# A change to a kernel

A Trainium2 kernel in Tile. Each change is traced through the code before it is run; then its result is given, and at the end why.

## The inputs

From the reference program:

~~~python
D_MODEL = 1024
BATCH = 1
SEQ = 2048
DEPTH = 1
DEC_BATCH = 8
DEC_SEQ = 8
PAST_LEN = 2048
PAGE_SIZE = 128
H_RET = D_MODEL // 256
DK_RET = 128
DV_RET = 128
H_SB = D_MODEL // 128
D_SB = 64
RET_W = H_RET * DV_RET
SB_W = H_SB * D_SB
MIX_W = RET_W + SB_W
IN_W = 4 * RET_W + 3 * SB_W
D_FF = ((8 * D_MODEL // 3 + 127) // 128) * 128
CONV_W = 3
BLOCK = 128
ROPE_BASE = 10000.0
EPS = 1e-6
N_ADA = 6
SB_BIAS_INIT = -8.0
kernel_name = "hymba_retention_stickbreaking_convffn_step"
_drawn_inputs = setup_inputs
def setup_inputs(seed: int = 0) -> dict:
    key = jax.random.key(seed)
    ks = jax.random.split(key, 24)
    f32 = jnp.float32
    n_pages = PAST_LEN // PAGE_SIZE
    n_used = DEC_BATCH * n_pages
    n_phys = n_used + max(1, n_used // 4)
    def nrm(k, shape, s):
        return jax.random.normal(k, shape, f32) * s
    page_table = jax.random.permutation(ks[4], n_phys)[:n_used].reshape(DEC_BATCH, n_pages).astype(jnp.int32)
    return {
        'x_prompt': nrm(ks[0], (BATCH, SEQ, D_MODEL), 1.0),
        'x_sample': nrm(ks[1], (DEC_BATCH, DEC_SEQ, D_MODEL), 1.0),
        'cache_k_pages': nrm(ks[2], (DEPTH, n_phys, PAGE_SIZE, H_SB, D_SB), 1.0),
        'cache_v_pages': nrm(ks[3], (DEPTH, n_phys, PAGE_SIZE, H_SB, D_SB), 1.0),
        'page_table': page_table,
        'state_ret': nrm(ks[5], (DEPTH, DEC_BATCH, H_RET, DK_RET, DV_RET), 0.5),
        'state_conv': nrm(ks[6], (DEPTH, DEC_BATCH, CONV_W - 1, D_FF), 1.0),
        'c_prompt': nrm(ks[7], (BATCH, D_MODEL), 1.0),
        'c_sample': nrm(ks[8], (DEC_BATCH, D_MODEL), 1.0),
        'w_ada': nrm(ks[9], (DEPTH, D_MODEL, N_ADA * D_MODEL), 0.5 * D_MODEL ** -0.5),
        'b_ada': nrm(ks[10], (DEPTH, N_ADA * D_MODEL), 0.02),
        'norm_mix': 1.0 + nrm(ks[11], (DEPTH, D_MODEL), 0.02),
        'w_in': nrm(ks[12], (DEPTH, D_MODEL, IN_W), D_MODEL ** -0.5),
        'ret_gn': 1.0 + nrm(ks[13], (DEPTH, RET_W), 0.02),
        'sb_gn': 1.0 + nrm(ks[14], (DEPTH, SB_W), 0.02),
        'sb_bias': SB_BIAS_INIT + nrm(ks[23], (DEPTH, H_SB), 0.1),
        'w_out': nrm(ks[15], (DEPTH, MIX_W, D_MODEL), MIX_W ** -0.5),
        'norm_ffn': 1.0 + nrm(ks[16], (DEPTH, D_MODEL), 0.02),
        'w_up_gate': nrm(ks[17], (DEPTH, D_MODEL, D_FF), D_MODEL ** -0.5),
        'w_up_val': nrm(ks[18], (DEPTH, D_MODEL, D_FF), D_MODEL ** -0.5),
        'conv_w': nrm(ks[19], (DEPTH, CONV_W, D_FF), CONV_W ** -0.5),
        'conv_b': nrm(ks[20], (DEPTH, D_FF), 0.02),
        'w_down': nrm(ks[21], (DEPTH, D_FF, D_MODEL), D_FF ** -0.5),
        'norm_final': 1.0 + nrm(ks[22], (D_MODEL,), 0.02),
    }
def setup_inputs(seed=0):
    import zlib
    import numpy as np
    out = dict(_drawn_inputs(seed))
    spreads = {}
    factors = {'ret_gn': 8.0,
     'sb_gn': 8.0,
     'sb_bias': 7.2,
     'norm_ffn': 2.92,
     'conv_b': 8.0,
     'norm_final': 2.819}
    for name, (base, spread) in spreads.items():
        noise = np.random.default_rng([zlib.crc32(name.encode()), seed]).standard_normal(out[name].shape)
        drawn = base * np.exp(spread * noise) if base else spread * noise
        out[name] = __import__('jax').numpy.asarray(drawn.astype(out[name].dtype))
    for name, factor in factors.items():
        out[name] = (out[name] * factor).astype(out[name].dtype)
    return out
~~~

## The kernel

This version passes the check below. Parts that the changes do not touch are left out, as marked.

~~~python
import numpy as np
import concourse.bass as bass
from concourse import mybir
F32 = mybir.dt.float32
F32R = mybir.dt.float32r
I32 = mybir.dt.int32
AF = mybir.ActivationFunctionType
ALU = mybir.AluOpType
PSUM = bass.MemoryType.PSUM
DRAM = bass.MemoryType.DRAM
P = 128
D = 1024
KT = D // P
SEQ = 2048
NB = 4
TB = SEQ // NB
NT = TB // P
DB = 8
DS = 8
NS = DB * DS
HR = 4
HS = 8
DH = 64
IN_W = 3584
DFF = 2816
FT = DFF // P
PAST = 2048
PAGE = 128
NPG = PAST // PAGE
NPHYS = 160
EPS = 1e-6
SCALE = 0.125
RQ, RK, RV, RG, SQ, SK, SV = 0, 512, 1024, 1536, 2048, 2560, 3072
PARTS = [(0, 6), (6, 12), (12, 18), (18, 22)]
def _consts():
# ... lines 36 to 38 left out
    pos = np.concatenate([np.arange(SEQ), np.tile(PAST + np.arange(DS), DB)]).astype(f4)
# ... lines 40 to 46 left out
    def decays(c):
        idx = np.arange(c)
        diff = (idx[None, :] - idx[:, None]).astype(np.float64)
        qd = np.exp((idx + 1)[None, :] * lg[:, None])
        kd = np.exp((c - 1 - idx)[None, :] * lg[:, None])
        pre = np.where(diff[None] >= 0, np.exp(-(idx + 1)[None, :, None] * lg[:, None, None]), 0.0)
        return pre * dks, qd, kd * dks, np.exp(c * lg)
# ... lines 54 to 104 left out
ROT, CON, WHERE, CDS = _consts()
C_SMALL = WHERE["dect"][0]
class _Stream:
    def __init__(self, gen, total):
        self.gen, self.total, self.got, self.live = gen, float(total), 0.0, True
    def step(self):
        try:
            got = next(self.gen)
        except StopIteration:
            self.live = False
            return True
        if got is None:
            return False
        self.got += got
        return True
def _weave(streams, until=None):
    while any(s.live for s in streams) and (until is None or until.live):
        for s in sorted((s for s in streams if s.live), key=lambda s: s.got / s.total):
            if s.step():
                break
        else:
            raise RuntimeError("streams wait for each other")
def body(tc, I, O):
# ... lines 128 to 131 left out
    def T(pl, shape, dt, tag):
        count[0] += 1
        return pl.tile(shape, dt, tag=tag, name=f"{tag}_{count[0]}")
    def tt(eng, o, a, b, op):
        eng.tensor_tensor(o, a, b, op)
    def f(ap):
        return ap.bitcast(F32)
    def dma(eng, o, i):
        eng.dma_start(f(o) if o.dtype == F32R else o, f(i) if i.dtype == F32R else i)
    def ld(o, i):
        dma(sp, o, i)
    def sv(o, i):
        dma(sp, o, i)
    def split(hi, lo, src, eng=dve):
        act.copy(hi, src)
        tt(eng, lo, src, f(hi), ALU.subtract)
# ... lines 148 to 153 left out
    dram_cm = tc.tile_pool(name="dram", bufs=1, space=DRAM)
# ... lines 155 to 175 left out
    cp_cm = tc.tile_pool(name="con", bufs=1)
# ... lines 177 to 179 left out
    c9_cm = tc.tile_pool(name="c9", bufs=1, side="right")
# ... lines 181 to 186 left out
    def cc(n, p=P):
        o, w = WHERE[n]
        return con[:p, o : o + w]
    def load_c(pl, n, p=P):
        o, w = WHERE[n]
        t = T(pl, [p, w], F32, "c_" + n)
        ld(t, I["con"][:p, o : o + w])
        return t
    ident = cc("ident")
    coef = [T(cp, [P, KT, 9], F32, f"coef{i}") for i in range(4)]
    vecs = T(cp, [P, 108], F32, "vecs")
    carry = T(cp, [P, FT, 2], F32, "carry")
    pool.memset(carry, 0.0)
    scarry = T(cp, [P, FT, DB, 2], F32, "scarry")
    ahead, gnm, first_gates, first_in = {}, [], {}, {}
    TILES = [(i, i * P, P) for i in range(NT)]
    V_NM, V_NF, V_CW, V_CB, V_SG = 0, 8, 16, 82, 104
    sm_cm = tc.tile_pool(name="small", bufs=3)
    wraw_cm = tc.tile_pool(name="wraw", bufs=2)
    whl_cm = tc.tile_pool(name="whl", bufs=6)
    wraw, whl, small = wraw_cm.__enter__(), whl_cm.__enter__(), sm_cm.__enter__()
    act_cm = tc.tile_pool(name="act", bufs=1)
    actp = act_cm.__enter__()
    acts = [T(actp, [P, 4, 2, TB + NS], F32R, f"act{i}") for i in range(2)]
    def psum_pools(nd, nz, na):
        cms = [
            tc.tile_pool(name="psd", bufs=nd, space=PSUM, reuse_waits="tile"),
            tc.tile_pool(name="psz", bufs=nz, space=PSUM, reuse_waits="tile"),
        ]
        if na:
            cms.append(tc.tile_pool(name="psa", bufs=na, space=PSUM))
        return cms, [c.__enter__() for c in cms]
    ps_cms, (psd, psz, psa) = psum_pools(4, 3, 1)
    def pd():
        return T(psd, [P, 512], F32, "d")
    def pz():
        return T(psz, [P, 512], F32, "z")
    def w_split(src, a, b, eng=dve):
        hi = T(whl, [P, a * b], F32R, "whl").rearrange("p (a b) -> p a b", a=a)
        lo = T(whl, [P, a * b], F32R, "whl").rearrange("p (a b) -> p a b", a=a)
        split(hi, lo, src, eng)
        return hi, lo
    def w_fm(src, c0):
        raw = T(wraw, [P, 2048], F32, "raw").rearrange("p (a b) -> p a b", a=8)
        ld(raw, src[:, c0 : c0 + 256].rearrange("(k p) c -> p k c", p=P))
        for m in range(2):
            yield w_split(raw[:, :, m * P : (m + 1) * P], 8, P)
    def w_rows(src, r0, n, c0, pl=None):
        for r in range(r0, r0 + n, 4):
            m = min(4, r0 + n - r)
            raw = T(pl or wraw, [P, 2048], F32, "raw").rearrange("p (a b) -> p a b", a=4)
            ld(
                raw[:, :m],
                src[r * P : (r + m) * P, c0 : c0 + 512].rearrange("(k p) c -> p k c", p=P),
            )
            yield r - r0, raw[:, :m]
    def w_tm(src, r0, n, c0):
        for r, raw in w_rows(src, r0, n, c0):
            for q in range(0, raw.shape[1], 2):
                yield r + q, w_split(raw[:, q : q + 2], 2, 512)
    def mm3(ps, s, m, start, stop):
        (sh, sl), (mh, ml) = s, m
        pe.matmul(ps, sh, mh, start=start, stop=False)
        pe.matmul(ps, sh, ml, start=False, stop=False)
        pe.matmul(ps, sl, mh, start=False, stop=stop)
    def tok_mm(ps, x, w, start, stop):
        if isinstance(x, tuple):
            mm3(ps, x, w, start, stop)
        else:
            pe.matmul(ps, x, w[0], start=start, stop=False)
            pe.matmul(ps, x, w[1], start=False, stop=stop)
    def fold(ps, n, pl):
        if n == P:
            return ps
        s = T(pl, [P, 512], F32, "hf")[:n]
        act.copy(s, ps[n : 2 * n])
        tt(dve, s, ps[:n], s, ALU.add)
        return s
    def side_by_side(x):
        return x.rearrange("p c n -> p (c n)")
    def act_rows(k, tile, smp):
        i, o, n = tile
        if i == NT:
            return side_by_side(smp[:, k])
        return acts[k // 4][:, k % 4, 0, o : o + n], acts[k // 4][:, k % 4, 1, o : o + n]
    def chunks(t):
        return [(0, 512)] if t == 512 else [(0, 288), (288, 576)]
    def fm_banks(t):
        return [(pd() if c0 == 0 else pz(), c0, c1) for c0, c1 in chunks(t)]
    def fm_chunk(wt, acts, ps, c0, c1, ks=range(KT)):
        for k in ks:
            a = acts[k // 4][:, k % 4]
            mm3(ps, (wt[0][:, k, :], wt[1][:, k, :]), (a[:, 0, c0:c1], a[:, 1, c0:c1]), k == 0, k == KT - 1)
    def dense_fm(wt, acts, t):
        out = fm_banks(t)
        for k in range(KT):
            a = acts[k // 4][:, k % 4]
            for ps, c0, c1 in out:
                mm3(
                    ps[:, : c1 - c0], (wt[0][:, k, :], wt[1][:, k, :]), (a[:, 0, c0:c1], a[:, 1, c0:c1]),
                    k == 0, k == KT - 1,
                )
        return out
    def by_tile(tiles, k0, n):
        order = [(k, tile) for k in range(k0, k0 + 2) for tile in tiles]
        return sorted(order, key=lambda kt: kt[1]) if k0 == n - 2 else order
    def dense_pair(wts, acts, t, features=False):
        outs = [fm_banks(t) for _ in wts]
        for h in range(2):
            for wt, out in zip(wts, outs):
                if features:
                    for ps, c0, c1 in out:
                        fm_chunk(wt, acts, ps[:, : c1 - c0], c0, c1, range(h * 4, h * 4 + 4))
                elif t == 512:
                    fm_chunk(wt, acts, out[0][0][:, h * 256 : h * 256 + 256], h * 256, h * 256 + 256)
                else:
                    ps, c0, c1 = out[h]
                    fm_chunk(wt, acts, ps[:, : c1 - c0], c0, c1)
        return outs
    def fm_tiles(src, c0, acts, t, wts):
        if wts:
            yield from enumerate(dense_pair(wts, acts, t, t != 512))
        else:
            for m, wt in enumerate(w_fm(src, c0)):
                yield m, dense_fm(wt, acts, t)
    def rstd_of(ss, n, scale, p=P):
        t = T(small, [P, 8], F32, "rs_a")
        r = T(small, [P, 8], F32, "rs_b")
        pool.tensor_scalar(t[:p, :n], ss, scale, EPS, ALU.mult, ALU.add)
        tt(pool, r[:p, :n], t[:p, :n], nhalf[:p, :n], ALU.pow)
        return r
    def row_rstd(x, junks, p=P):
        ss = T(small, [P, 2], F32, "ss")
        for c, junk in enumerate(junks):
            act.activation(junk[:p, :512], x[:p, c * 512 : (c + 1) * 512], AF.Square, accum_out=ss[:p, c : c + 1])
        return rows_rstd(ss, p)
    def rows_rstd(ss, p=P):
        t = T(small, [P, 1], F32, "sst")
        tt(pool, t[:p], ss[:p, 0:1], ss[:p, 1:2], ALU.add)
        return rstd_of(t[:p], 1, 1.0 / D, p)
    def row_norm(x, out, junk, p=P):
        r = row_rstd(x, [junk[:, :512], junk[:, 512:]], p)
        act.activation(out[:p, :], x[:p, :], AF.Copy, scale=r[:p, 0:1])
    def half_features(x, o, n, kh, A, B, acts, hpool):
        ks = slice(kh * 4, kh * 4 + 4)
        ps = pz()
        for k in range(4):
            pe.transpose(
                ps[:, k * n : (k + 1) * n], x[:n, k * P : (k + 1) * P], ident[:n, :n]
            )
        h = T(hpool, [P, 512], F32, "hf")
        if n == P and kh == 0:
            v = lambda a: a[:, : 4 * n].rearrange("p (k t) -> p k t", k=4)
            cf = lambda a: a[:, ks, 0:1].to_broadcast([P, 4, n])
            tt(dve, v(h), v(ps), cf(A), ALU.mult)
            tt(dve, v(h), v(h), cf(B), ALU.add)
        elif n == P:
            for k in range(4):
                c = slice(k * P, (k + 1) * P)
                act.activation(
                    h[:, c], ps[:, c], AF.Identity, bias=B[:, 4 + k, 0:1], scale=A[:, 4 + k, 0:1]
                )
        else:
            for k in range(4):
                v = lambda a: a[:, k * n : (k + 1) * n].rearrange("p (b t) -> p b t", b=DB)
                cf = lambda a: a[:, kh * 4 + k, 1:9].unsqueeze(2).to_broadcast([P, DB, DS])
                tt(dve, v(h), v(ps), cf(A), ALU.mult)
                tt(dve, v(h), v(h), cf(B), ALU.add)
        hi, lo = acts[:, :, 0, o : o + n], acts[:, :, 1, o : o + n]
        src = h[:, : 4 * n].rearrange("p (k t) -> p k t", k=4)
        act.copy(hi, src)
        tt(pool if n == P and kh else dve, lo, src, f(hi), ALU.subtract)
    def to_features(xs, o, n, A, B, acts, hpool):
        for kh in range(2):
            half_features(xs[kh], o, n, kh, A, B, acts[kh], hpool)
    def sb_norm(o, n, pl, gain, tag):
        w = min(P, n)
        nt = n // w
        sq = T(pl, [P, n], F32, "sbsq")
        act.activation(sq, o, AF.Square)
        yield
        pm = pz()
        for t in range(nt):
            pe.matmul(pm[:w, 2 * t : 2 * t + 2], sq[:, t * w : (t + 1) * w], cc("bo2"), start=True, stop=True)
        ms = T(small, [P, 8], F32, "sbms")
        dve.tensor_copy(ms[:w, : 2 * nt], pm[:w, : 2 * nt])
        r = rstd_of(ms[:w, : 2 * nt], 2 * nt, 1.0 / DH, w)
        r4 = T(small, [P, 4, 4], F32, "sbr4")
        rh = T(small, [P, 8], F32R, "sbrh")
        rv = r[:w, : 2 * nt].rearrange("p (t a) -> p t a", a=2)
        rhv = rh[:w, : 2 * nt].rearrange("p (t a) -> p t a", a=2)
        pool.tensor_copy(rhv, rv)
        pool.tensor_copy(r4[:w, :nt, 0:2], f(rhv))
        tt(pool, r4[:w, :nt, 2:4], rv, f(rhv), ALU.subtract)
        yield
        pt = pz()
        for t in range(nt):
            pe.transpose(pt[:4, t * w : (t + 1) * w], r4[:w, t, :], ident[:w, :w])
        rt = T(pl, [P, n], F32R, "sbsq")[:4]
        act.copy(rt, pt[:4, :n])
        yield
        pb = pz()
        pe.matmul(pb[:, :n], sel4, rt, start=True, stop=True)
        out = T(pl, [P, n], F32, tag)
        dve.scalar_tensor_tensor(out, o, gain, pb[:, :n], ALU.mult, ALU.mult)
        return out
    def prep(pl, kp):
        sg = T(pl, [P, D], F32, "hj")[:9]
        act.activation(sg, c9, AF.Sigmoid)
        tt(dve, c9, c9, sg, ALU.mult)
        ps = pz()
        for k in range(KT):
            pe.transpose(ps[:, k * 16 : k * 16 + 9], c9[:, k * P : (k + 1) * P], ident[:9, :9])
        s18 = T(kp, [P, KT, 18], F32R, "s18")
        split(s18[:, :, 0:9], s18[:, :, 9:18], ps[:, : KT * 16].rearrange("p (k s) -> p k s", s=16)[:, :, 0:9])
        return s18
    def vectors(pl):
        rows = T(pl, [108, P], F32, "vrows")
        for nme, o, n in (
            ("norm_mix", V_NM, 8), ("norm_ffn", V_NF, 8), ("conv_w", V_CW, 66),
            ("conv_b", V_CB, 22), ("sb_gn", V_SG, 4),
        ):
            src = I[nme][0]
            if nme == "conv_w":
                src = src.rearrange("j (a p) -> (j a) p", p=P)
            else:
                src = src.rearrange("(a p) -> a p", p=P)
            ld(rows[o : o + n, :], src)
        ps = pz()
        pe.transpose(ps[:, :108], rows, ident[:108, :108])
        dve.tensor_copy(vecs, ps[:, :108])
    def state_rows(pl):
        ps = pz()
        for half in range(2):
            r = T(pl, [P, 2048], F32, "raw")[:16, : DFF // 2]
            ld(r, I["state_conv"][0].rearrange("b j d -> (b j) d")[:, half * (DFF // 2) : (half + 1) * (DFF // 2)])
            for q in range(FT // 2):
                i = half * (FT // 2) + q
                pe.transpose(ps[:, i * 16 : (i + 1) * 16], r[:, q * P : (q + 1) * P], ident[:16, :16])
        dve.tensor_copy(
            scarry, ps[:, : FT * 16].rearrange("p (i b j) -> p i b j", i=FT, b=DB)
        )
    def ada(pl, s18, js, first=None):
        for j in js:
            ar = T(pl, [P, 512], F32, "ar")[:19]
            if first is not None:
                ps = pd()
                for k0, raw in first.pop(j, None) or w_rows(I["w_ada"][0], 0, KT, j * 512, pl):
                    for q in range(0, 4, 2):
                        w = w_split(raw[:, q : q + 2], 2, 512)
                        for k in range(2):
                            for c in range(2):
                                n = k0 + q + k
                                pe.matmul(
                                    ps[:18, :], s18[:, n, :], w[c][:, k, :],
                                    start=n + c == 0, stop=n == KT - 1 and c == 1,
                                )
                    yield
                act.copy(ar[:18, :], ps[:18, :])
            else:
                for k0, raw in w_rows(I["w_ada"][0], 0, KT, j * 512):
                    ps = pz()
                    for q in range(0, 4, 2):
                        wt = w_split(raw[:, q : q + 2], 2, 512)
                        for k in range(2):
                            for c in range(2):
                                pe.matmul(
                                    ps[:18, :], s18[:, k0 + q + k, :], wt[c][:, k, :],
                                    start=q + k + c == 0, stop=q + k + c == 4,
                                )
                    if k0 == 0:
                        act.copy(ar[:18, :], ps[:18, :])
                    else:
                        tt(dve, ar[:18, :], ar[:18, :], ps[:18, :], ALU.add)
                    yield 1.8
            ld(ar[18:19, :], I["b_ada"][:, j * 512 : (j + 1) * 512])
            kind, half = divmod(j, 2)
            if kind in (2, 5):
                i = kind // 3
                for sel, dst, n in (("selp", gp_sc[i], P), ("sels", gs_sc[i], NS)):
                    p2 = pz()
                    pe.matmul(p2[:n, :], cc(sel, 19), ar, start=True, stop=True)
                    s = T(pl, [P, 512], F32, "hf")
                    dve.tensor_copy(s[:n, :], p2[:n, :])
                    sv(dst[:, half * 512 : (half + 1) * 512], s[:n, :])
            else:
                p2 = pz()
                for q in range(4):
                    pe.matmul(
                        p2[:, q * 16 : q * 16 + 9], ar[:, q * P : (q + 1) * P], cc("fold", 19),
                        start=True, stop=True,
                    )
                pv = p2[:, :64].rearrange("p (q s) -> p q s", s=16)[:, :, 0:9]
                ks = slice(half * 4, half * 4 + 4)
                if kind in (0, 3):
                    dve.tensor_copy(coef[1 + 2 * (kind // 3)][:, ks, :], pv)
                else:
                    v0 = V_NM if kind == 1 else V_NF
                    nv = vecs[:, v0 + half * 4 : v0 + half * 4 + 4]
                    dve.scalar_tensor_tensor(
                        coef[2 * (kind // 3)][:, ks, :], pv, 1.0,
                        nv.unsqueeze(2).to_broadcast([P, 4, 9]), ALU.add, ALU.mult,
                    )
            yield 0.9
    def raw_features(hp, xT):
        for i, o, n in TILES + [(NT, TB, NS)]:
            x = T(hp, [P, D], F32, "hx")
            ld(x[:n], xp[o : o + n, :] if i < NT else xs)
            junk = T(hp, [P, D], F32, "hj")
            r = row_rstd(x, [junk[:, :512], junk[:, 512:]], n)
            dve.tensor_scalar(x[:n], x[:n], r[:n, 0:1], None, ALU.mult)
            for kh in range(2):
                ps = pz()
                for k in range(4):
                    pe.transpose(
                        ps[:, k * n : (k + 1) * n], x[:n, (kh * 4 + k) * P : (kh * 4 + k + 1) * P], ident[:n, :n]
                    )
                src = ps[:, : 4 * n].rearrange("p (k t) -> p k t", k=4)
                (act.copy if kh else dve.tensor_copy)(xT[:, kh * 4 : kh * 4 + 4, o : o + n], src)
            yield
    def modulate(xT, A, B, acts, ks):
        for k in ks:
            x = xT[:, k, :]
            if k % 2:
                act.activation(x[:, :TB], x[:, :TB], AF.Identity, bias=B[:, k, 0:1], scale=A[:, k, 0:1])
            else:
                dve.tensor_scalar(x[:, :TB], x[:, :TB], A[:, k, 0:1], B[:, k, 0:1], ALU.mult, ALU.add)
            v = x[:, TB:].rearrange("p (b t) -> p b t", b=DB)
            for c, op in ((A, ALU.mult), (B, ALU.add)):
                tt(pool, v, v, c[:, k, 1:9].unsqueeze(2).to_broadcast([P, DB, DS]), op)
            hi, lo = acts[k // 4][:, k % 4, 0, :], acts[k // 4][:, k % 4, 1, :]
            act.copy(hi, x)
            tt(pool if k % 2 else dve, lo, x, f(hi), ALU.subtract)
    def in_rows(g, ip, i):
        x = T(ip, [P, D], F32, "vst" if i == 2 else "xt")
        ld(x, xp[g * TB + i * P : g * TB + (i + 1) * P, :])
        r = row_rstd(x, [T(ip, [P, 512], F32, "hf") for _ in range(2)])
        act.activation(x, x, AF.Copy, scale=r[:, 0:1])
        return x[:, :512], x[:, 512:]
    def in_block(g, ip, smp):
        samp = g == 0
        t = TB + (NS if samp else 0)
        rt = T(ip, [P, 2, t], F32, "rot")
        ld(rt[:, :, :TB], I["rot"][:, :, g * TB : (g + 1) * TB].rearrange("c p t -> p c t"))
        if samp:
            ld(rt[:, :, TB:], I["rot"][:, :, SEQ:].rearrange("c p t -> p c t"))
        tiles = TILES + ([(NT, TB, NS)] if samp else [])
        if g:
# ... lines 535 to 537 left out
        def put(dst, dst_s, st):
            sv(dst.rearrange("c p t -> p c t"), st[:, :, :TB])
            if samp:
                sv(dst_s.rearrange("c p t -> p c t"), st[:, :, TB:])
# ... lines 542 to 601 left out
        def fin_rv(i, n, ps):
            s = T(ip, [P, 512], F32, "hf")
            act.copy(s[:n], ps[:n])
            sv(rv_sc[g][i] if i < NT else rvs_sc, s[:n])
        def fin_rg(i, n, ps):
            s = T(ip, [P, 512], F32, "hf")
            act.activation(s[:n], ps[:n], AF.Sigmoid)
            tt(dve, s[:n], ps[:n], s[:n], ALU.mult)
            tt(pool, s[:n], s[:n], gnm[0][:n], ALU.mult)
            sv(rg_sc[g][i] if i < NT else rgs_sc, s[:n])
        def ret_qk():
            for j2 in range(2):
                for col, sc, ss in ((RQ, rq_sc, rqs_sc), (RK, rk_sc, rks_sc)):
                    for m, outs in fm_tiles(w_in, col + j2 * 256, acts, t, first_in.pop((g, j2, col), None)):
                        h = 2 * j2 + m
                        o = T(ip, [P, t], F32, "kf")
                        for ps, c0, c1 in outs:
# ... lines 619 to 621 left out
                            act.copy(sw[64:128, :n], ps[0:64, :n])
                            tt(dve, o[:, c0:c1], ps[:, :n], rt[:, 0, c0:c1], ALU.mult)
                            tt(pool, sw[:, :n], sw[:, :n], rt[:, 1, c0:c1], ALU.mult)
                            tt(dve, o[:, c0:c1], o[:, c0:c1], sw[:, :n], ALU.add)
                        sv(sc[g][h], o[:, :TB])
# ... lines 627 to 629 left out
        def next_weights():
            col = RQ if g + 1 == NB - 1 else SQ
            first_in[g + 1, 0, col] = list(w_fm(w_in, col))
        def look_ahead():
            if g + 1 < NB:
                for i in range(3):
                    ahead[(g + 1, i)] = in_rows(g + 1, ip, i)
        def stick():
            yield from sb_qk()
            if g == NB - 1:
                look_ahead()
            yield from token_major(SV, fin_v)
            done.add(("in", g))
        def retn():
            yield from ret_qk()
            yield from token_major(RV, fin_rv)
            if g < NB - 1:
                look_ahead()
            yield from token_major(RG, fin_rg, next_weights if g < NB - 1 else None)
            done.add(("ret", g))
        if g == NB - 1:
            yield from retn()
            yield from stick()
        else:
            yield from stick()
            yield from retn()
    def decode(dp):
        pt32 = T(dp, [1, DB * NPG], I32, "ptab")
# ... lines 658 to 678 left out
        def page(src, b, n, tag):
            i = b * NPG + n
            if len(loads) < 8:
                r = sp.value_load(pt32[0:1, i : i + 1], min_val=0, max_val=NPHYS - 1)
            else:
                with tc.issue_after(loads[-8].ins):
                    r = sp.value_load(pt32[0:1, i : i + 1], min_val=0, max_val=NPHYS - 1)
            t = T(dp, [P, 512], F32, tag)
            loads.append(sp.dma_start(t, src[bass.ds(r, 1)].rearrange("a p d -> (a p) d")))
            return t
# ... lines 689 to 765 left out
        def v_load(pr, bi, n):
            b = 2 * pr + bi
            vh = vhs[pr, bi, n] = T(dp, [P, 2, 512], F32R, "vhl")
            if n == NPG:
                ld(vh[:DS], vs_sc[:, b * DS : (b + 1) * DS, :].rearrange("c p d -> p c d"))
            else:
                split(vh[:, 0], vh[:, 1], page(pages_v, b, n, "page"))
# ... lines 773 to 785 left out
        def v_out(b):
            tm = vhs.pop(b)
            ps = pz()
            for j in range(4):
                pe.matmul(ps[:, j * DS : (j + 1) * DS], tm[:, j * P : (j + 1) * P], cc("gsum"), start=True, stop=True)
            dve.tensor_copy(oT[:, :, b * DS : (b + 1) * DS], ps[:, : 4 * DS].rearrange("p (j t) -> p j t", j=4))
# ... lines 792 to 794 left out
        def v_step():
            if nv >= 2 and vs[nv - 2][2] == 0:
                v_out(2 * vs[nv - 2][0] + vs[nv - 2][1])
            if 1 <= nv <= len(vs):
                v_mm(*vs[nv - 1])
            if nv < len(vs):
                v_load(*vs[nv])
# ... lines 802 to 822 left out
        for j in range(4):
            m = yield from steps(sb_norm(oT[:, j, :], NS, dp, vecs[:, V_SG + j : V_SG + j + 1], "dm"), 0.2)
            mh = T(dp, [P, 2, NS], F32R, "dmh")
            split(mh[:, 0], mh[:, 1], m)
            sv(mixs_sc[4 + j], mh)
        done.add("decode")
    def group_norm(ps, gg, qd, pl, n):
        mv = T(pl, [P, HR, 2], F32, "mv")
        for h in range(HR):
            st = T(pl, [P, 6], F32, "bst")
            dve.bn_stats(st[:n], ps[:n, h * P : (h + 1) * P])
            dve.bn_aggr(mv[:n, h, :], st[:n])
        va = T(pl, [P, HR], F32, "va")
        tt(pool, va[:n], mv[:n, :, 1], qd, ALU.mult)
        tt(pool, va[:n], va[:n], qd, ALU.mult)
        r = rstd_of(va[:n], HR, 1.0, n)
        tt(pool, r[:n, :HR], r[:n, :HR], qd, ALU.mult)
        nm = T(pl, [P, HR], F32, "nm")
        tt(pool, nm[:n], mv[:n, :, 0], r[:n, :HR], ALU.mult)
        pool.tensor_scalar(nm[:n], nm[:n], -1.0, None, ALU.mult)
        on = T(pl, [P, 512], F32, "on")
        for h in range(HR):
            act.activation(
# ... lines 846 to 849 left out
        return on
    def ret_out(on, n, pl, dst):
        pt = pz()
        for h in range(HR):
            pe.transpose(pt[:, h * n : (h + 1) * n], on[:n, h * P : (h + 1) * P], ident[:n, :n])
        pv = pt[:, : HR * n].rearrange("p (h t) -> p h t", h=HR)
        for h2 in range(0, HR, 2):
            mh = T(pl, [P, 2, 2, n], F32R, "rmh")
            split(mh[:, :, 0, :], mh[:, :, 1, :], pv[:, h2 : h2 + 2])
            for h in range(2):
                sv(dst(h2 + h), mh[:, h])
    def retention(rp):
        dect = load_c(rp, "dect")
        S = [None]
# ... lines 864 to 910 left out
        def third(c):
            g, i = divmod(c, NT)
            ret_out(st.pop(c), P, rp, lambda h: mix_sc[g][h][:, :, i * P : (i + 1) * P])
            if i == NT - 1:
                done.add(("rdone", g))
        total = NB * NT
        for t in range(total + 3):
            if t >= 3:
                third(t - 3)
                yield 0.5
            if 1 <= t <= total:
                second(t - 1)
                yield 2.6
            if t < total:
                while ("ret", t // NT) not in done:
                    yield None
                first(t)
                yield 1.3
        sv(O["ret_state_prompt"].rearrange("h k v -> k h v"), S[0].rearrange("p (h v) -> p h v", h=HR))
    def retention_sample(rp):
        decs = load_c(rp, "decs", NS)
        while ("ret", 0) not in done:
            yield None
        v = T(rp, [P, 512], F32, "rv")
        ld(v[:NS], rvs_sc)
        gg = T(rp, [P, 512], F32, "rg")
        ld(gg[:NS], rgs_sc)
        po = T(psa, [P, 512], F32, "acc")
        for h in range(HR):
            hs = slice(h * P, (h + 1) * P)
            qT = T(rp, [P, NS], F32, "sqT")
            ld(qT, rqs_sc[h])
            kT = T(rp, [P, NS], F32, "skT")
            ld(kT, rks_sc[h])
            S = [T(rp, [P, 4, P], F32, "rmh") for _ in range(2)]
            for half in range(2):
                ld(S[half], I["state_ret"][0, half * 4 : half * 4 + 4, h].rearrange("b k v -> k b v"))
            ps = pz()
            pe.matmul(ps[:NS, :NS], kT, qT, start=True, stop=True)
            sc = T(rp, [NS, NS], F32, "ssc")
            tt(dve, sc, ps[:NS, :NS], decs[:, h * NS : (h + 1) * NS], ALU.mult)
            ps = pz()
            pe.transpose(ps[:NS, :P], kT, ident)
            km = T(rp, [NS, P], F32, "skm")
            dve.tensor_scalar(km, ps[:NS, :P], cc("kdecs", NS)[:, h : h + 1], None, ALU.mult)
            qz = T(rp, [P, DB * (NS + DS)], F32, "km")
            pool.memset(qz, 0.0)
            pool.tensor_copy(
                qz.rearrange("p (b s) -> p b s", b=DB)[:, :, 0:DS], qT.rearrange("p (b t) -> p b t", b=DB)
            )
            pe.matmul(po[:NS, hs], sc, v[:NS, hs], start=True, stop=False)
            for b in range(DB):
                pe.matmul(po[:NS, hs], qz[:, b * NS : (b + 1) * NS], S[b // 4][:, b % 4, :], start=False, stop=b == DB - 1)
            for half in range(2):
                vm = T(rp, [NS, 4, P], F32, "scd")
                tt(
                    dve, vm, v[:NS, hs].unsqueeze(1).to_broadcast([NS, 4, P]),
                    cc("rowmask", NS)[:, half * 4 : half * 4 + 4].unsqueeze(2).to_broadcast([NS, 4, P]),
                    ALU.mult,
                )
                ps = pz()
                pe.matmul(ps, km, vm.rearrange("p b v -> p (b v)"), start=True, stop=True)
                sh = S[half].rearrange("p b v -> p (b v)")
                dve.scalar_tensor_tensor(sh, sh, CDS[1][h], ps, ALU.mult, ALU.add)
                sv(O["ret_state_sample"][half * 4 : half * 4 + 4, h].rearrange("b k v -> k b v"), S[half])
            yield 4.0
        ret_out(group_norm(po, gg, cc("qdecs", NS), rp, NS), NS, rp, lambda h: mixs_sc[h])
        yield 1.0
    def attention(blocks, tp):
        units = [(g, j, a, s) for g in blocks for j in range(4) for a in range(2) for s in range(g, -1, -1)]
        qs, kv, As, hl, accs, cys, o2s, posts = {}, {}, {}, {}, {}, {}, {}, []
        def qk(u, i):
            g, j, a, s = units[u]
            h, diag, ds = 2 * j + a, s == g, slice(a * DH, (a + 1) * DH)
            if i == 0:
                if diag:
                    qs[g, h] = T(tp, [P, 512], F32R, "aq")
                    for c in range(2):
                        ld(qs[g, h][c * 64 : c * 64 + 64], q_sc[g][j][c, ds, :])
                kk = T(tp, [P, 2, 512], F32R, "akk")
                for c in range(2):
                    ld(kk[c * 64 : c * 64 + 64], k_sc[s][j][:, ds, :].rearrange("c p t -> p c t"))
                vv = T(tp, [P, NT, P], F32R, "avv")
                ld(vv, v_sc[s][:, :, h, :].rearrange("i p d -> p i d"))
                kv[u] = kk, vv
            kk = kv[u][0]
            n = (i + 1) * P if diag else 512
            z = pz()
            for c in range(2):
                pe.matmul(z[:, :n], qs[g, h][:, i * P : (i + 1) * P], kk[:, c, :n], start=c == 0, stop=c == 1)
            be = T(tp, [P, 512], F32, "abe")
            om = T(tp, [P, 520], F32, "aom")
            act.activation(om[:, :n], z[:, :n], AF.Sigmoid, bias=nb[:, h : h + 1], scale=-SCALE)
            act.activation(be[:, :n], z[:, :n], AF.Sigmoid, bias=bb[:, h : h + 1], scale=SCALE)
            if diag:
                for tl, fill in ((om, 1.0), (be, 0.0)):
                    pool.affine_select(
                        tl[:, n - P : n], tl[:, n - P : n], pattern=[[-1, P]],
                        compare_op=ALU.is_gt, fill=fill, base=0, channel_multiplier=1,
                    )
                pool.memset(om[:, n : n + 1], 1.0)
                init = 1.0
            else:
                pool.tensor_copy(om[:, n : n + 1], cys[i])
                init = cys[i]
            rv = om[:, 0:n][:, ::-1]
            dve.tensor_tensor_scan(rv, rv, rv, init, ALU.mult, ALU.bypass)
            if s > 0:
                cys[i] = T(tp, [P, 1], F32, f"acy{i}")
                pool.tensor_copy(cys[i], om[:, 0:1])
            tt(dve, be[:, :n], be[:, :n], om[:, 1 : n + 1], ALU.mult)
            As[u, i] = be
        def turn(u, kt):
            g, j, a, s = units[u]
            i0 = kt if s == g else 0
            ps = pz()
            for i in range(i0, NT):
                pe.transpose(ps[:, i * P : (i + 1) * P], As[u, i][:, kt * P : (kt + 1) * P], ident)
            cs = slice(i0 * P, 512)
            ah, al = T(tp, [P, 512], F32R, "ahl"), T(tp, [P, 512], F32R, "ahl")
            split(ah[:, cs], al[:, cs], ps[:, cs])
            hl[u, kt] = ah, al
        def av(u, kt):
            g, j, a, s = units[u]
            cs = slice(kt * P if s == g else 0, 512)
            if s == g and kt == 0:
                accs[0] = T(psa, [P, 512], F32, "acc")
            for c, m in enumerate(hl.pop((u, kt))):
                pe.matmul(
                    accs[0][:, cs], kv[u][1][:, kt, :], m[:, cs],
                    start=(s == g and kt == 0 and c == 0), stop=(s == 0 and kt == NT - 1 and c == 1),
                )
            if s == 0 and kt == NT - 1:
                if a == 0:
                    o2s[0] = T(tp, [P, 512], F32, "o2")
                lo = T(tp, [P, 512], F32, "sbsq")[:64]
                act.copy(lo, accs[0][64:128, :])
                tt(dve, o2s[0][a * DH : (a + 1) * DH, :], accs[0][0:64, :], lo, ALU.add)
                if a == 1:
                    posts.append(post(g, j, o2s[0]))
        def post(g, j, o2):
            m = yield from sb_norm(o2, 512, tp, vecs[:, V_SG + j : V_SG + j + 1], "sbsq")
            mh = [T(tp, [P, 512], F32R, "ahl") for _ in range(2)]
            split(mh[0], mh[1], m)
            for c in range(2):
                sv(mix_sc[g][4 + j][:, c, :], mh[c])
            if j == 3:
                done.add(("attn", g))
        total = 4 * len(units)
        t = 0
        while t < total + 6 or posts:
            if 5 <= t < total + 5:
                turn(*divmod(t - 5, 4))
            if 6 <= t < total + 6:
                av(*divmod(t - 6, 4))
            if t < total:
                while ("in", units[t // 4][0]) not in done:
                    yield None
                qk(*divmod(t, 4))
            if posts:
                try:
                    next(posts[0])
                except StopIteration:
                    posts.pop(0)
            t += 1
            yield 1.3
    def out_block(g, xpools, fp, samp):
        t = TB + (NS if samp else 0)
        tiles = TILES + ([(NT, TB, NS)] if samp else [])
        cost = 10.4 * t / 512
        while ("attn", g) not in done or ("rdone", g) not in done:
            yield None
        xpool = xpools()
        gates = [load_g(0, half, fp, samp and xpool) for half in range(2)]
        smp = T(xpool, [P, KT, 2, NS], F32R, "smp") if samp else None
        for k in range(KT):
            ld(acts[k // 4][:, k % 4, :, :TB], mix_sc[g][k])
            if samp:
                ld(smp[:, k], mixs_sc[k])
        x2, ss = [], []
        for i, o, n in tiles:
            x = T(xpool, [P, 1024], F32, "ff")
            ld(x[:n], xp[g * TB + o : g * TB + o + n, :] if i < NT else xs)
            x2.append(x)
            ss.append(T(small, [P, 2], F32, f"os{i}"))
        xn = []
        for half in range(2):
            pss = [pd() if i < NT else pz() for i, _, _ in tiles]
            for k0, (hi, lo) in w_tm(w_out, 0, KT, half * 512):
                for k, tile in by_tile(tiles, k0, KT):
                    tok_mm(
                        pss[tile[0]], act_rows(k, tile, smp), (hi[:, k - k0, :], lo[:, k - k0, :]),
                        k == 0, k == KT - 1,
                    )
                yield cost / 2
            cs = slice(half * 512, half * 512 + 512)
            for i, o, n in tiles:
                residual(pss[i], gates[half][i == NT], x2[i], half, n, fp, dve if half else pool)
                if half == 0:
                    junk = T(fp, [P, 512], F32, "hf")
                    act.activation(junk[:n], x2[i][:n, cs], AF.Square, accum_out=ss[i][:n, 0:1])
                else:
                    xa, xb = T(fp, [P, 512], F32, "c"), T(fp, [P, 512], F32, "a")
                    act.activation(xa[:n], x2[i][:n, cs], AF.Square, accum_out=ss[i][:n, 1:2])
                    r = rows_rstd(ss[i], n)
                    act.activation(xa[:n], x2[i][:n, :512], AF.Copy, scale=r[:n, 0:1])
                    dve.tensor_scalar(xb[:n], x2[i][:n, 512:], r[:n, 0:1], None, ALU.mult)
                    xn.append((xa, xb))
        for i, o, n in tiles:
            to_features(xn[i], o, n, coef[2], coef[3], acts, fp)
            yield 1.0
        return x2
    def load_g(i, half, fp, spool):
        cs = slice(half * 512, half * 512 + 512)
        gm = T(fp, [P, 512], F32, "gp")
        ld(gm, gp_sc[i][:, cs])
        gs = None
        if spool:
            gs = T(spool, [P, 512], F32, "gs")[:NS]
            ld(gs, gs_sc[i][:, cs])
        return gm, gs
    def residual(ps, gate, x2, half, n, fp, eng):
        cs = slice(half * 512, half * 512 + 512)
        tmp = T(fp, [P, 512], F32, "hf")
        tt(dve, tmp[:n], fold(ps, n, fp)[:n], gate[:n, :], ALU.mult)
        tt(eng, x2[:n, cs], x2[:n, cs], tmp[:n], ALU.add)
    def ffn_block(g, x2, fp, samp, after=None):
        t = TB + (NS if samp else 0)
        tiles = TILES + ([(NT, TB, NS)] if samp else [])
        cost = 10.4 * t / 512
        gfs = [load_g(1, half, fp, samp and fp) for half in range(2)]
        got, ss, ends = None, {}, []
        ordered = tiles[NT:] + tiles[:NT]
        def gate(fi, outs):
            cw = lambda j: vecs[:, V_CW + j * FT + fi : V_CW + j * FT + fi + 1]
            cb = vecs[:, V_CB + fi : V_CB + fi + 1]
            a = T(fp, [P, 2 + TB + (DB * 10 if samp else 0)], F32, "a")
            c = T(fp, [P, t], F32, "c")
            pool.tensor_copy(a[:, 0:2], carry[:, fi, :])
            if samp:
                a3 = a[:, 2 + TB :].rearrange("p (b t) -> p b t", b=DB)
                pool.tensor_copy(a3[:, :, 0:2], scarry[:, fi])
            for ps, c0, c1 in outs:
                p1 = min(c1, TB)
                if p1 > c0:
                    act.copy(a[:, 2 + c0 : 2 + p1], ps[:, : p1 - c0])
                if c1 > TB:
                    act.copy(a3[:, :, 2:10], ps[:, TB - c0 : c1 - c0].rearrange("p (b t) -> p b t", b=DB))
                act.activation(c[:, c0:c1], ps[:, : c1 - c0], AF.Identity, bias=cb, scale=cw(2))
            pool.tensor_copy(carry[:, fi, :], a[:, TB : TB + 2])
            for j in (1, 0):
                dve.scalar_tensor_tensor(c[:, :TB], a[:, j : j + TB], cw(j), c[:, :TB], ALU.mult, ALU.add)
            if samp:
                pool.tensor_copy(scarry[:, fi], a3[:, :, 8:10])
                c3 = c[:, TB:].rearrange("p (b t) -> p b t", b=DB)
                for j in (1, 0):
                    dve.scalar_tensor_tensor(c3, a3[:, :, j : j + DS], cw(j), c3, ALU.mult, ALU.add)
            act.activation(a[:, :t], c, AF.Sigmoid)
            tt(pool, c, c, a[:, :t], ALU.mult)
            return c
        for f0, f1 in PARTS:
            ffs = {}
            last = f1 == FT
            for fa in range(f0, f1, 2):
                us = []
                if fa == 0:
                    wts = first_gates.pop(g, None) or list(w_fm(w_ug, 0))
                    for m, outs in enumerate(dense_pair(wts, acts, t)):
                        us.append(gate(m, outs))
                    yield cost
                else:
                    for m, wt in enumerate(w_fm(w_ug, fa * P)):
                        us.append(gate(fa + m, dense_fm(wt, acts, t)))
                        yield cost / 2
                if samp and fa:
                    conv_state(fa - 2, fp)
                for m, wt in enumerate(w_fm(w_uv, fa * P)):
# ... lines 1188 to 1200 left out
            def one(pss, tile, fi, w, q):
                i, o, n = tile
                x, xs = ffs[fi]
                tok_mm(
                    pss[i], side_by_side(xs) if i == NT else (x[:, 0, o : o + n], x[:, 1, o : o + n]),
                    (w[0][:, q, :], w[1][:, q, :]), fi == f0, fi == f1 - 1,
                )
            if samp and last:
                conv_state(FT - 2, fp)
            def finish(i, o, n, nf, eng):
                y = T(fp, [P, 2 * t], F32, "ff")
                act.activation(y[:n, :512], x2[i][:n, 512:], AF.Square, accum_out=ss[i][:n, 1:2])
                tt(eng, y[:n, 512:D], x2[i][:n, 512:], nf[:n], ALU.mult)
                yield
                r = rows_rstd(ss[i], n)
                act.activation(y[:n, :512], x2[i][:n, :512], AF.Copy, scale=r[:n, 0:1])
                dve.tensor_scalar(y[:n, 512:D], y[:n, 512:D], r[:n, 0:1], None, ALU.mult)
                sv(O["y_prompt"][g * TB + o : g * TB + o + n, :] if i < NT else O["y_sample"], y[:n, :D])
            for half in range(2):
                if last and half and after is not None:
                    got = yield from after
                if last:
                    nf = T(fp, [P, 512], F32, "gp")
# ... lines 1224 to 1255 left out
    def conv_state(fi, fp):
        s = T(fp, [P, 512], F32, "hf")
        ps = pz()
        for q in range(2):
            cs = T(fp, [P, 18], F32, "cvc")
            pool.tensor_copy(cs[:, 0:2], carry[:, fi + q, :])
            pool.tensor_copy(cs[:, 2:18], scarry[:, fi + q].rearrange("p b j -> p (b j)"))
            pe.transpose(ps[:18, q * P : (q + 1) * P], cs, ident)
        act.copy(s[:18, : 2 * P], ps[:18, : 2 * P])
        cs = slice(fi * P, (fi + 2) * P)
        sv(O["conv_state_prompt"][:, cs], s[0:2, : 2 * P])
        sv(O["conv_state_sample"].rearrange("b j d -> (b j) d")[:, cs], s[2:18, : 2 * P])
    def steps(gen, cost):
        while True:
            try:
                next(gen)
            except StopIteration as e:
                return e.value
            yield cost
    def chain(*gens):
        for g in gens:
            yield from g
    tile_pool = lambda name, bufs=1: tc.tile_pool(name=name, bufs=bufs, reuse_waits="tile")
    with tile_pool("in1", 2) as ip0:
        ip = _Bufs(ip0, dict(xt=2, rot=1, hf=3, st=2, kf=2, vst=1, ar=1, s18=1, gnm=1))
        with tile_pool("head", 2) as hp0:
# ... lines 1282 to 1305 left out
        with tile_pool("dec", 2) as dp0:
            dp = _Bufs(
                dp0,
                dict(smp=1, page=3, khl=2, vhl=3, aT=10, qsm=1, ksm=1, oT=1,
                     tm=1, sbsq=1, dm=1, dmh=1, ptab=1, sbc=1, dbias=1, m8n=1),
            )
            smp = T(dp, [P, KT, 2, NS], F32R, "smp")
# ... lines 1313 to 1320 left out
        with tile_pool("ret", 1) as rp0, tile_pool("att0", 2) as tp0:
            rp = _Bufs(rp0, dict(rmh=3, qT=2, kT=1, rv=2, rg=2, scd=2, km=1, on=3, S=2, bst=4, mv=2, nm=2, va=2))
            tp = _Bufs(tp0, dict(aq=1, abe=6, aom=2, ahl=4, o2=1, sbsq=1))
            ins.total, ins.got = 650.0 - ins.got, 0.0
            _weave([
                ins,
                rest,
                _Stream(chain(retention_sample(rp), retention(rp)), 100.0),
                _Stream(attention([0], tp), 60),
            ])
    right = lambda name, bufs=1: tc.tile_pool(name=name, bufs=bufs, side="right", reuse_waits="tile")
    att_cm, x3_cm = right("att", 2), right("x3")
    tp = _Bufs(att_cm.__enter__(), dict(abe=8, aom=2, ahl=6, o2=1, sbsq=1))
    with tile_pool("mlp") as fp0:
        fp = _Bufs(fp0, dict(ff=12, hf=3, a=2, c=3, gp=4))
        side_pool = []
        def last_pool():
            att_cm.__exit__(None, None, None)
            side_pool.append(_Bufs(x3_cm.__enter__(), dict(ff=5, gs=2, smp=1, a=2, c=4, hf=4)))
            return side_pool[0]
        state = []
        def mlps():
            st = yield from out_block(0, lambda: fp, fp, False)
            for g in range(3):
                nxt = out_block(g + 1, last_pool if g == 2 else lambda: fp, fp, g == 2)
                st = yield from ffn_block(g, st, fp, False, nxt)
            state.append(st)
        _weave([_Stream(mlps(), 1230.0), _Stream(attention([1, 2, 3], tp), 420)])
    with tile_pool("mlp3") as fp0:
        fp = _Two(side_pool[0], ("a", "c", "hf"), _Bufs(fp0, dict(ff=9, gp=4, gs=2, cvc=4)))
        for _ in ffn_block(3, state[0], fp, True):
# ... lines 1352 to 1356 left out
class _Bufs:
    def __init__(self, pool, bufs):
        self.pool, self.bufs = pool, bufs
    def tile(self, shape, dt, tag, name):
        if tag in self.bufs:
            return self.pool.tile(shape, dt, tag=tag, name=name, bufs=self.bufs[tag])
        return self.pool.tile(shape, dt, tag=tag, name=name)
class _Two:
    def __init__(self, first, tags, second):
        self.first, self.tags, self.second = first, tags, second
    def tile(self, shape, dt, tag, name):
        return (self.first if tag in self.tags else self.second).tile(shape, dt, tag=tag, name=name)
_INS = [
# ... lines 1370 to 1373 left out
_OUTS = [
# ... lines 1375 to 1385 left out
def kernel(**inputs):
    import concourse.bacc as _bacc
    import concourse.tile as _tile
    from concourse.bass_utils import run_bass_kernel_spmd as _run
    nc = _bacc.Bacc("TRN2", target_bir_lowering=False, num_devices=1)
    arrays, ins, outs = {}, {}, {}
# ... lines 1392 to 1394 left out
    for key, a in arrays.items():
        ins[key[3:]] = nc.dram_tensor(key, a.shape, mybir.dt.from_np(a.dtype), kind="ExternalInput").ap()
    for name, shape, _ in _OUTS:
        outs[name] = nc.dram_tensor(f"out_{name}", shape, F32, kind="ExternalOutput").ap()
# ... lines 1399 to 1403 left out
~~~

## The check

Each version is built for the chip and then run in the instruction-level simulator with its race detector on. The run must end, and the outputs must be finite and agree with the reference within bounds. A version can fail by a data race, a semaphore race, a deadlock, NaN or inf, wrong values, a read of memory that it has not written, or a refusal by the build. The simulator fills memory that was never written with NaN and refuses most reads of bytes that still belong to an earlier tile. Tile gives a tile its slot at its first write; tiles of one tag take their slots in the order in which the code first writes them, while other ready work may be reordered; a deadlock over slots is found when the kernel is built. The race detector takes semaphore waits and drains, with what follows from them, as order. Queue order serves between TensorE's matmuls and transposes, except in the row-tile case below; on another engine it does not order a compute instruction's write after an earlier compute instruction's read, whatever the distance. It also counts as data races, when nothing orders them, two engines on one PSUM bank and 32-partition quadrant, reads included; two matmuls from different row tiles of one tiling mode into one bank and quadrant; and two Pool instructions in which different Q7 cores both read or both write the same 16 partitions, the cores being counted from each operand's start partition. A wait on an engine's compute instruction covers its earlier compute instructions. Most reads of SBUF or PSUM bytes last written under another tensor's name are refused, padding included.

## Change 1, to the kernel above

~~~diff
--- before.py
+++ after.py
@@ -378,6 +378,7 @@
         pool.tensor_copy(rhv, rv)
         pool.tensor_copy(r4[:w, :nt, 0:2], f(rhv))
         tt(pool, r4[:w, :nt, 2:4], rv, f(rhv), ALU.subtract)
+        yield
         yield
         pt = pz()
         for t in range(nt):
~~~

### Trace

1. The diff has one hunk. In `sb_norm`, after `tt(pool, r4[:w, :nt, 2:4], rv, f(rhv), ALU.subtract)`, a second bare `yield` is added before `pt = pz()`. No instruction, shape or index changes. What changes is where the later parts fall among other streams: `pt` (PSUM tag "z"), `rt` (tag "sbsq"), `pb` ("z"), and `out` (tag "sbsq" or "dm").

2. There are two callers. `decode` runs `steps(sb_norm(oT[:, j, :], NS, dp, ..., "dm"), 0.2)`, and `attention` runs `post`, which is advanced once per turn by `next(posts[0])`. `sb_norm` had three yields and now has four, so `post` needs five `next` calls where it needed four.

3. Decode caller: each j runs to its end before the next j, so its own tiles "sbsq" and "dm" in `dp` keep their order. The extra stop adds 0.2 to `got`, which slightly shifts the weave. PSUM "z" tiles held across the added yield: `pm` was already read by `dve.tensor_copy(ms...)` before it, and `pt` is not yet made. No bank is held open by the new stop.

4. Of the data held across the stop, `r4` comes from `small` with 3 slots. Its tag "sbr4" is used only in `sb_norm`. Decode and attention([0]) may both be alive there, giving at most two open at once, which fits.

5. Attention caller, first block: `attention([0], tp)` uses `_Bufs(tp0, dict(aq=1, abe=6, aom=2, ahl=4, o2=1, sbsq=1))`. For g = 0, `range(g, -1, -1)` gives s = 0 only, so units are (0,0,0,0), (0,0,1,0), (0,1,0,0), and so on, each four turns long. `av` for unit u at kt = 3 runs at t = 4u + 9.

6. Trips before the change: u = 1 (j = 0, a = 1) ends at t = 13 and appends the post. The four `next` calls fall at t = 13 (`sq`), 14 (`pm`, `rstd_of`, `r4`), 15 (`pt`, `rt`) and 16 (`pb`, `out`, the split). At t = 17 `av` of u = 2 writes `lo` of tag "sbsq". The post was then closed one turn earlier.

7. Trips after the change: t = 13 `sq`, t = 14 `pm` and `r4`, t = 15 nothing, t = 16 `pt` and `rt`, t = 17 `pb`, `out`, split. Within turn 17, `av(*divmod(t - 6, 4))` stands before `next(posts[0])`, so u = 2's `lo` is written in the code between `rt` and `out`. The "sbsq" order becomes sq, rt, lo, out on one slot.

8. Does that interleaving alone block? `lo` needs `rt` released. Its reader `pe.matmul(pb[:, :n], sel4, rt, ...)` comes later in the code but may be scheduled ahead, as it needs only `rt` and a "z" bank. So `lo` can get the slot; this part need not block.

9. Can `lo` be released? Its only reader is `tt(dve, o2s[0][a * DH : (a + 1) * DH, :], accs[0][0:64, :], lo, ALU.add)`. For u = 2, a = 0, so `o2s[0] = T(tp, [P, 512], F32, "o2")` is new and this add is its first write. Tag "o2" has one slot. The old o2 belongs to the post of j = 0, and its last reader is `dve.scalar_tensor_tensor(out, o, gain, pb[:, :n], ...)`.

10. That reader is the first write of `out`, which has tag "sbsq" and must follow `lo` in the single slot. The cycle is: `out` waits for `lo` to be released, `lo` waits for the add, the add waits for the old o2, and the old o2 waits for `out`. Reordering ready work does not help, because tiles of one tag are first written in code order. Before the change, `out` preceded `lo`, and the chain was acyclic.

11. Does the weave alter this? Both events lie in one iteration of one generator, with no yield between `av` and `next(posts[0])` except the wait on ("in", 0), which does not advance posts. The order is fixed on every schedule.

12. Later blocks: for g = 1, a pass has s = 1 then s = 0, so the next `lo` comes eight turns after t0, and the five calls are over by then. The cycle belongs to block 0.

13. The left-out lines (retention, in_block and others) do not touch `tp`'s "sbsq" or "o2" as printed. No race or wrong value precedes this, since slot cycles appear at the build. The forecast is a slot deadlock between "sbsq" and "o2" in attention block 0, certain on every schedule.

Verdict before the run: it deadlocks (chance of passing: 4 in 100).

### Result

The version deadlocked.

~~~text
DeadlockException: Deadlock detected!
Tile aq_2404_13034 (needed by I-13035, InstDMACopy from kernel.py::140) is waiting for a slot of tag 'aq' of pool 'att0' (bufs=1); all of that tag's slots are held by aq_2304_12634.
Tile akk_2505_13474 (needed by I-13475, InstDMACopy from kernel.py::140) is waiting for a slot of tag 'akk' of pool 'att0' (bufs=2); all of that tag's slots are held by akk_2305_12637, akk_2405_13037.
Tile acc_2354_12826 (needed by I-12827, InstMatmult from kernel.py::1040) is waiting for a slot of tag 'acc' of pool 'psa' (bufs=1); all of that tag's slots are held by acc_2252_12422.
Tile avv_2406_13040 (needed by I-13041, InstDMACopy from kernel.py::140) is waiting for a slot of tag 'avv' of pool 'att0' (bufs=2); all of that tag's slots are held by avv_2202_12206, avv_2306_12640.
Tile o2_2334_12768 (needed by I-12771, InstTensorTensor from kernel.py::136) is waiting for a slot of tag 'o2' of pool 'att0' (bufs=1); all of that tag's slots are held by o2_2134_11920.
Tile sbsq_2340_12788 (needed by I-12789, InstTensorScalarPtr from kernel.py::392) is waiting for a slot of tag 'sbsq' of pool 'att0' (bufs=1); all of that tag's slots are held by sbsq_2335_12769.
Tile kT_2440_13210 (needed by I-13211, InstDMACopy from kernel.py::140) is waiting for a slot of tag 'kT' of pool 'ret' (bufs=1); all of that tag's slots are held by kT_2394_13006.
Tile qT_2493_13441 (needed by I-13442, InstDMACopy from kernel.py::140) is waiting for a slot of tag 'qT' of pool 'ret' (bufs=2); all of that tag's slots are held by qT_2393_13004, qT_2439_13208.
Tile rv_2495_13445 (needed by I-13446, InstDMACopy from kernel.py::140) is waiting for a slot of tag 'rv' of pool 'ret' (bufs=2); all of that tag's slots are held by rv_2395_13008, rv_2441_13212.
Tile z_2379_12944 (needed by I-12945, InstMatmult from kernel.py::1001) is waiting for a slot of tag 'z' of pool 'psz' (bufs=3); all of that tag's slots are held by z_2339_12786, z_2351_12818, z_2376_12935.
[cut]
~~~

## Trying a fix

Steps 7 to 10 found this: o2_2334 waits for o2_2134, and sbsq_2340, the `out` written at kernel.py::392, waits for sbsq_2335, the `lo` whose add needs o2_2334. Both tags have bufs=1. A second "sbsq" slot breaks the cycle; `abe`, equal in size, can lend it. The message is cut.

~~~diff
--- before.py
+++ after.py
@@ -1322,5 +1322,5 @@
         with tile_pool("ret", 1) as rp0, tile_pool("att0", 2) as tp0:
             rp = _Bufs(rp0, dict(rmh=3, qT=2, kT=1, rv=2, rg=2, scd=2, km=1, on=3, S=2, bst=4, mv=2, nm=2, va=2))
-            tp = _Bufs(tp0, dict(aq=1, abe=6, aom=2, ahl=4, o2=1, sbsq=1))
+            tp = _Bufs(tp0, dict(aq=1, abe=5, aom=2, ahl=4, o2=1, sbsq=2))
             ins.total, ins.got = 650.0 - ins.got, 0.0
             _weave([
~~~

With two slots, `lo` takes the slot of `sq`, `out` that of `rt`, and the old o2 is released. The space total stays equal, since both tags hold 2048 bytes per partition. The risk is `abe=5`: in block 0 `turn(t - 5)` is the last reader of the tile written five turns before and stands ahead of `qk(t)`, so five are just enough. The add still waits for `out`, later in its own turn, which needs only a "z" bank. Passing is likely. Chance of passing: 88 in 100.

The patched version passed the check.

The run confirms that block 0 builds, fits and passes the check with two "sbsq" slots and five "abe" slots; it was not run on a chip. The patch cures the fault and keeps the added `yield` for every caller. It gives up one of the six "abe" slots of `att0`. The argument and the run show that five suffice, but not that five are the least: no run had four, and a ready `turn` may be scheduled ahead of its place in the code. The later blocks' pool keeps `sbsq=1`, and their units leave at least eight turns between writes of `lo`, so no other printed place needs mending. The two counts were not tested apart.

## Why change 1 failed

The deciding rule is given by the check: tiles of one tag are first written in the order of the code, and a cycle of slot waits is found at the build. Before the change, the post of j = 0 wrote `out` at t = 16, one turn ahead of the next `lo`. Every wait for "sbsq" and "o2" there led back to earlier code, so one slot of each tag was enough.

On a chip. The build stops while the instructions are being ordered, so no program exists and nothing reaches a chip.

The trace in hindsight. Steps 5 to 7, 9 and 10 decided it, and they hold: the turn counts, the order of `lo` before `out`, and the one-slot "o2" that closes the cycle. The message settles step 8's doubt: `lo` holds the slot, so it did get past `rt`. Step 4's "Decode and attention([0]) may both be alive there" does not fit the printed nesting: decode takes its tiles from `dp`, and `with tile_pool("dec", 2) as dp0:` closes before the block that opens `att0` and starts `attention([0], tp)`. Step 13's word on omitted lines is unproved. Neither bears on the cycle. The patched version leaves the order of step 7 as it is and supplies the slot that this order needs.

To carry over. When a yield is added to a generator that is stepped once per turn beside code sharing its tags, list the first writes turn by turn for the shortest block, and check whether a tile now queued ahead can hold the slot that the one behind it needs, while its own release waits, directly or through another tag whose slots are all held, on the one behind it.
